# A change to a kernel

A Trainium2 kernel in Tile. Each change is traced through the code before it is run; then its result is given, and at the end why.

## The inputs

From the reference program:

~~~python
D_MODEL = 1024
BATCH = 1
SEQ = 1024
DEPTH = 2
N_A_LAYERS = DEPTH // 2
N_B_LAYERS = DEPTH - N_A_LAYERS
GDN_HEADS = 8
GDN_DK = 128
GDN_DV = 128
GDN_KDIM = GDN_HEADS * GDN_DK
GDN_VDIM = GDN_HEADS * GDN_DV
QKV_DIM = 2 * GDN_KDIM + GDN_VDIM
GDN_PROJ_DIM = QKV_DIM + GDN_VDIM + 2 * GDN_HEADS
CONV_WIDTH = 4
CHUNK = 64
SB_HEADS = 8
SB_DH = D_MODEL // SB_HEADS
SB_DIM = SB_HEADS * SB_DH
Q_BLOCK = 128
D_FF = -(-8 * D_MODEL // (3 * 256)) * 256
EPS = 1e-6
kernel_name = "yoco_gated_deltanet_stick_breaking"
_drawn_inputs = setup_inputs
def setup_inputs(seed: int = 0) -> dict:
    key = jax.random.key(seed)
    ks = jax.random.split(key, 17)
    f32 = jnp.float32
    def dense(k, shape, fan_in, scale=1.0):
        return jax.random.normal(k, shape, f32) * (scale * fan_in ** -0.5)
    def gain(k, shape):
        return 1.0 + 0.02 * jax.random.normal(k, shape, f32)
    out_scale = (2 * DEPTH) ** -0.5
    x = jax.random.normal(ks[0], (BATCH, SEQ, D_MODEL), f32)
    attn_norm = gain(ks[1], (DEPTH, D_MODEL))
    ffn_norm = gain(ks[2], (DEPTH, D_MODEL))
    gdn_w_in = dense(ks[3], (N_A_LAYERS, D_MODEL, GDN_PROJ_DIM), D_MODEL)
    gdn_conv_w = jax.random.normal(ks[4], (N_A_LAYERS, CONV_WIDTH, QKV_DIM), f32) * CONV_WIDTH ** -0.5
    gdn_a_log = jnp.log(jax.random.uniform(ks[5], (N_A_LAYERS, GDN_HEADS), f32, 1.0, 16.0))
    dt = jnp.exp(jax.random.uniform(ks[6], (N_A_LAYERS, GDN_HEADS), f32,
                                    math.log(1e-3), math.log(1e-1)))
    gdn_dt_bias = dt + jnp.log(-jnp.expm1(-dt))
    gdn_o_gain = gain(ks[7], (N_A_LAYERS, GDN_DV))
    gdn_w_out = dense(ks[8], (N_A_LAYERS, GDN_VDIM, D_MODEL), GDN_VDIM, out_scale)
    kv_norm = gain(ks[9], (D_MODEL,))
    w_kv = dense(ks[10], (D_MODEL, 2 * SB_DIM), D_MODEL)
    k_gain = gain(ks[11], (SB_DH,))
    sb_w_q = dense(ks[12], (N_B_LAYERS, D_MODEL, SB_DIM), D_MODEL)
    sb_q_gain = gain(ks[13], (N_B_LAYERS, SB_DH))
    sb_w_out = dense(ks[14], (N_B_LAYERS, SB_DIM, D_MODEL), SB_DIM, out_scale)
    ffn_w_gu = dense(ks[15], (DEPTH, D_MODEL, 2 * D_FF), D_MODEL)
    ffn_w_down = dense(ks[16], (DEPTH, D_FF, D_MODEL), D_FF, out_scale)
    return {"x": x, "attn_norm": attn_norm, "ffn_norm": ffn_norm,
            "gdn_w_in": gdn_w_in, "gdn_conv_w": gdn_conv_w, "gdn_a_log": gdn_a_log,
            "gdn_dt_bias": gdn_dt_bias, "gdn_o_gain": gdn_o_gain, "gdn_w_out": gdn_w_out,
            "kv_norm": kv_norm, "w_kv": w_kv, "k_gain": k_gain,
            "sb_w_q": sb_w_q, "sb_q_gain": sb_q_gain, "sb_w_out": sb_w_out,
            "ffn_w_gu": ffn_w_gu, "ffn_w_down": ffn_w_down}
def setup_inputs(seed=0):
    import zlib
    import numpy as np
    out = dict(_drawn_inputs(seed))
    spreads = {}
    factors = {'attn_norm': 5.203,
     'ffn_norm': 4.965,
     'gdn_o_gain': 8.0,
     'kv_norm': 23.269,
     'k_gain': 22.451,
     'sb_q_gain': 22.782}
    for name, (base, spread) in spreads.items():
        noise = np.random.default_rng([zlib.crc32(name.encode()), seed]).standard_normal(out[name].shape)
        drawn = base * np.exp(spread * noise) if base else spread * noise
        out[name] = __import__('jax').numpy.asarray(drawn.astype(out[name].dtype))
    for name, factor in factors.items():
        out[name] = (out[name] * factor).astype(out[name].dtype)
    return out
~~~

## The kernel

This version passes the check below. Parts that the changes do not touch are left out, as marked.

~~~python
from contextlib import ExitStack
import concourse.bass as bass
import concourse.tile as tile
from concourse import mybir
from concourse.masks import make_identity
from concourse._compat import with_exitstack
F32 = mybir.dt.float32
F32R = mybir.dt.float32r
U8 = mybir.dt.uint8
AF = mybir.ActivationFunctionType
ALU = mybir.AluOpType
AX = mybir.AxisListType
PSUM = bass.MemoryType.PSUM
DRAM = bass.MemoryType.DRAM
P = 128
EPS = 1e-6
@with_exitstack
def yoco_kernel(
    ctx: ExitStack,
    tc: tile.TileContext,
    x: bass.AP,
    attn_norm: bass.AP,
# ... lines 23 to 35 left out
    ffn_w_gu: bass.AP,
    ffn_w_down: bass.AP,
    out: bass.AP,
):
    nc = tc.nc
    act, dve, pool, pe, sp = nc.scalar, nc.vector, nc.gpsimd, nc.tensor, nc.sync
    x2, out2 = x[0], out[0]
    S, D = x2.shape
    NT = S // P
    KT = D // P
    H = gdn_a_log.shape[1]
    CW = gdn_conv_w.shape[1]
    NU = gdn_conv_w.shape[2] // P
    FF = ffn_w_down.shape[1]
    NF = FF // P
    HB = S // 2
    NTH = NT // 2
    DK = P
    def pool_(name, bufs=1, space=None):
        kw = {} if space is None else {"space": space}
        return ctx.enter_context(tc.tile_pool(name=name, bufs=bufs, **kw))
    cpool = pool_("cpool")
# ... lines 58 to 61 left out
    def u_tile():
        return pu.tile([P, HB], F32, tag="u", name="ups")
    def i_tile(shape=(P, 4, P)):
        return pi.tile(list(shape), F32, tag="i", name="ips")
    def n_tile(shape=(P, S)):
        return main.tile(list(shape), F32, tag="n", name="n", bufs=4)
    def x_tile(dt=F32R):
        return main.tile([P, HB], dt, tag="x", name="x", bufs=4 * KT)
    def bc(ap, n=P):
        return ap.unsqueeze(2).broadcast_to([ap.shape[0], ap.shape[1], n])
    ident = cpool.tile([P, P], F32, name="ident")
    make_identity(nc, ident)
    ones = cpool.tile([P, 1], F32, name="ones")
    pool.memset(ones, 1.0)
    mhalf = cpool.tile([P, 4], F32, name="mhalf")
# ... lines 77 to 94 left out
    convc = cpool.tile([P, NR1], F32, name="convc")
    gains = cpool.tile([P, NR2], F32, name="gains")
    dve.tensor_copy(convc, vps[:, 0, :NR1])
    dve.tensor_copy(gains, vps[:, 1, :NR2])
    def gain_cols(i, j, n):
        return gains[:, offs[i] + j * n : offs[i] + (j + 1) * n]
# ... lines 101 to 103 left out
    g_k = gain_cols(4, 0, 1)
    og_half = cpool.tile([P, 1], F32, name="og_half")
    dve.tensor_scalar(og_half, gain_cols(3, 0, 1), 0.5, None, op0=ALU.mult)
    g_q = cpool.tile([P, 1], F32, name="g_q")
    dve.tensor_scalar(g_q, gain_cols(5, 0, 1), float(P) ** -0.5, None, op0=ALU.mult)
    def split(raw, tag, bufs, shape=None, where=None):
        shape = list(raw.shape) if shape is None else shape
        where = main if where is None else where
        hi = where.tile(shape, F32R, tag=tag, name=tag + "h", bufs=bufs)
        lo = where.tile(shape, F32R, tag=tag, name=tag + "l", bufs=bufs)
        act.copy(hi, raw)
        dve.tensor_tensor(lo, raw, hi, op=ALU.subtract)
        return hi, lo
    def raw_tile(shape):
        return main.tile(shape, F32, tag="raw", name="raw", bufs=2)
    def col_unit(w2, c0, gain=None):
        raw = raw_tile([P, KT, P])
        sp.dma_start(raw, w2[:, c0 : c0 + P].rearrange("(kt p) c -> p kt c", p=P))
        if gain is not None:
            pool.tensor_tensor(raw, raw, bc(gain), op=ALU.mult)
        return split(raw, "w", 4)
    def row_unit(w2, r, tag, bufs, where):
        raw = raw_tile([P, D])
        sp.dma_start(raw, w2[r * P : (r + 1) * P, :])
        return split(raw, tag, bufs, where=where)
    def proj_steps(xT, w, take, m=P):
        wh, wl = w
        for hf in range(2):
            o = u_tile()[:m]
            for kt in range(KT):
                xh, xl = xT[hf][kt]
                pe.matmul(o, wh[:, kt, :m], xh, start=kt == 0, stop=False)
                pe.matmul(o, wh[:, kt, :m], xl, start=False, stop=False)
                pe.matmul(o, wl[:, kt, :m], xh, start=False, stop=kt == KT - 1)
                yield 642
            take(hf, slice(hf * HB, (hf + 1) * HB), o)
    class Lookahead:
        def __init__(self, units, load):
            self.todo, self.load, self.ready = list(units), load, []
            self.fill(2)
        def fill(self, n):
            while len(self.ready) < n and self.todo:
                self.ready.append(self.load(self.todo.pop(0)))
        def get(self):
            w = self.ready.pop(0)
            self.fill(1)
            return w
    def run(gen):
        for _ in gen:
            pass
    def proj(*args, **kw):
        run(proj_steps(*args, **kw))
    def merge(*streams):
        streams = [[g, max(total, 1), 0] for g, total in streams]
        while streams:
            st = min(streams, key=lambda v: v[2] / v[1])
            try:
                st[2] += next(st[0])
            except StopIteration:
                streams.remove(st)
    class Norm:
        def __init__(self, gain):
            self.gain, self.xT, self.hn = gain, [], []
        def tile(self, ht):
            n = n_tile()
            ss = main.tile([P, 1], F32, tag="nss", name="nss", bufs=4)
            act.activation(n, ht, AF.Square, accum_out=ss)
            pool.tensor_scalar(ss, ss, 1.0 / D, EPS, op0=ALU.mult, op1=ALU.add)
            pool.tensor_tensor(ss, ss, mhalf[:, 0:1], op=ALU.pow)
            dve.tensor_scalar(n, ht, ss, None, op0=ALU.mult)
            self.hn.append(n)
            if len(self.hn) == NTH:
                self.half()
        def half(self):
            part = []
            for kt in range(KT):
                ps = i_tile()
                for j in range(NTH):
                    pe.transpose(ps[:, j, :], self.hn[j][:, kt * P : (kt + 1) * P], ident)
                xh, xl = x_tile(), x_tile()
                psf = ps.rearrange("p a b -> p (a b)")
                if self.gain is None:
                    act.copy(xh, psf)
                    dve.tensor_tensor(xl, psf, xh, op=ALU.subtract)
                else:
                    g = self.gain[:, kt : kt + 1]
                    act.activation(xh, psf, AF.Copy, scale=g)
                    dve.scalar_tensor_tensor(xl, psf, g, xh, op0=ALU.mult, op1=ALU.subtract)
                part.append((xh, xl))
            self.xT.append(part)
            self.hn = []
# ... lines 195 to 210 left out
    def load_rows(src):
        acc = []
        for t in range(NT):
            acc.append([x_tile(F32) for _ in range(2)])
            for nh in range(2):
                sp.dma_start(acc[t][nh], src[t * P : (t + 1) * P, nh * HB : (nh + 1) * HB])
        return acc
    def out_group(oT, w2, heads, put):
        hid, ws = [], []
        for hd in heads:
            raw = raw_tile([P, S])
            sp.dma_start(raw, oT[hd])
            parts = []
            for hf in range(2):
                src = raw[:, hf * HB : (hf + 1) * HB]
                ah, al = x_tile(), x_tile()
                act.copy(ah, src)
                dve.tensor_tensor(al, src, ah, op=ALU.subtract)
                parts.append((ah, al))
            hid.append(parts)
            ws.append(row_unit(w2, hd, "w", 4, main))
        return down_steps(hid, ws, put)
    def add_into(acc):
        def put(t, nh, ps):
            dve.tensor_tensor(acc[t][nh], acc[t][nh], ps, op=ALU.add)
        return put
    def h_tiles(hp):
        return [hp.tile([P, D], F32, tag="h", name="h", bufs=NT) for _ in range(NT)]
    def final_put(acc, h, done):
        def put(t, nh, ps):
            ns = slice(nh * HB, (nh + 1) * HB)
            dve.tensor_tensor(h[t][:, ns], acc[t][nh] if acc is not None else h[t][:, ns], ps, op=ALU.add)
            if nh == 1:
                done(t, h[t])
        return put
    def ffn(h, xT, w_gu, w_down, hp, done):
        f = 0
        while f < NF:
            n = 3 if (NF - f) % 3 == 0 or NF - f > 4 else 2
            hid = []
            for i in range(f, f + n):
                sg = n_tile()
                parts = []
                def gate(hf, sl, ps):
                    act.activation(sg[:, sl], ps, AF.Silu)
                def up(hf, sl, ps):
                    s = sg[:, sl]
                    dve.tensor_tensor(s, s, ps, op=ALU.mult)
                    ah = hp.tile([P, HB], F32R, tag="hid", name="hidh", bufs=18)
                    al = hp.tile([P, HB], F32R, tag="hid", name="hidl", bufs=18)
                    act.copy(ah, s)
                    dve.tensor_tensor(al, s, ah, op=ALU.subtract)
                    parts.append((ah, al))
# ... lines 264 to 269 left out
    with tc.tile_pool(name="xin", bufs=1) as xp:
        norm = Norm(g_attn[0])
        for t in range(NT):
            ht = xp.tile([P, D], F32, tag="h", name="h", bufs=NT)
            sp.dma_start(ht, x2[t * P : (t + 1) * P, :])
            norm.tile(ht)
        xT = norm.xT
    oT0 = dpool.tile([H, P, S], F32, name="oT0")
    gcd = dpool.tile([H, S], F32, name="gcd")
    with tc.tile_pool(name="gdn", bufs=1) as gp:
        def block_mask(b, lo, hi, cols):
            mf = n_tile((P, P))
            pool.memset(mf, 0.0)
            v = mf.rearrange("p (j r) -> p j r", r=2 * b)[:, :, cols]
            n = v.shape[2]
            pool.memset(v, 1.0)
            pool.affine_select(out=v, in_=v, pattern=[[-2 * b, P // (2 * b)], [0, n]], base=-lo,
                               channel_multiplier=1, compare_op=ALU.is_ge, fill=0.0)
            pool.affine_select(out=v, in_=v, pattern=[[2 * b, P // (2 * b)], [0, n]], base=hi,
                               channel_multiplier=-1, compare_op=ALU.is_ge, fill=0.0)
            return mf
        def low_mask(b):
            m8 = gp.tile([P, P], U8, name=f"mlow{b}")
            dve.tensor_copy(m8, block_mask(b, b, 2 * b - 1, slice(0, b)))
            return m8
        def up_mask(b):
            m8 = gp.tile([P, P], U8, name=f"mup{b}")
            dve.tensor_copy(m8, block_mask(b, 0, b - 1, slice(b, 2 * b)))
            return m8
        BB = 16
        NB = P // BB
        mdiag = gp.tile([P, NB, BB], F32, name="mdiag")
        dve.tensor_copy(mdiag.rearrange("p a b -> p (a b)"), block_mask(BB // 2, 0, BB - 1, slice(0, BB)))
        eye = gp.tile([P, BB], F32, name="eye")
# ... lines 304 to 307 left out
        pool.affine_select(out=e127, in_=e127, pattern=[[0, P]], base=-(P - 1), channel_multiplier=1,
                           compare_op=ALU.is_ge, fill=0.0)
# ... lines 310 to 317 left out
        al8 = gp.tile([64, 2], F32, name="al8")
# ... lines 319 to 326 left out
        rows = n_tile((64, S))
        pool.memset(rows, 0.0)
        sp1 = n_tile((64, S))
        def gates(hf, sl, ps):
            act.activation(rows[0:H, sl], ps[0:H], AF.Tanh, scale=0.5)
            act.activation(sp1[A8, sl], ps[A8], AF.Identity, bias=al8[A8, 1:2])
        proj(xT, ab_w, gates, m=64)
# ... lines 334 to 336 left out
        act.activation(sp2, sp2, AF.Exp, scale=-1.0)
# ... lines 338 to 340 left out
        dve.tensor_tensor_scan(rows[A8], cmask[A8], sp1[A8], 0.0, op0=ALU.mult, op1=ALU.add)
# ... lines 342 to 348 left out
        def col_tile(nm):
            return gp.tile([P, NT, H], F32, name=nm)
# ... lines 351 to 361 left out
        def conv_take(u):
            xr = n_tile((P, S + CW - 1))
            y = gp.tile([P, S], F32, tag="y", name="y", bufs=7)
            w = [convc[:, j * NU + u : j * NU + u + 1] for j in range(CW)]
            def take(hf, sl, ps):
                if hf == 0:
                    pool.memset(xr[:, 0 : CW - 1], 0.0)
                act.copy(xr[:, CW - 1 + sl.start : CW - 1 + sl.stop], ps)
                ys = y[:, sl]
                dve.tensor_scalar(ys, xr[:, sl], w[0], None, op0=ALU.mult)
                for j in range(1, CW):
                    dve.scalar_tensor_tensor(ys, xr[:, j + sl.start : j + sl.stop], w[j], ys, op0=ALU.mult, op1=ALU.add)
                th = half("tmp", 3).rearrange("p a b -> p (a b)")
                act.activation(th, ys, AF.Tanh, scale=0.5)
                dve.scalar_tensor_tensor(ys, th, 1.0, ys, op0=ALU.add, op1=ALU.mult)
            return y, take
        def z_take():
            sz = [half("sz", 3).rearrange("p a b -> p (a b)") for _ in range(2)]
            def take(hf, sl, ps):
                act.activation(sz[hf], ps, AF.Tanh, scale=0.5)
                dve.scalar_tensor_tensor(sz[hf], sz[hf], 1.0, ps, op0=ALU.add, op1=ALU.mult)
            return sz, take
        def half(tag, bufs=2):
            return gp.tile([P, 4, P], F32, tag=tag, name=tag, bufs=bufs)
        def small(tag, bufs=4):
            return gp.tile([P, 4], F32, tag=tag, name=tag, bufs=bufs)
        def transpose4(src):
            ps = i_tile()
            for j in range(4):
                pe.transpose(ps[:, j, :], src(j), ident)
            return ps
        def mm4(lhs, rhs):
            ps = i_tile()
            for j in range(4):
                pe.matmul(ps[:, j, :], lhs[:, j, :], rhs[:, j, :], start=True, stop=True)
            return ps
        def mbc(m):
            return m.unsqueeze(1).broadcast_to([P, 4, P])
        ys, st = {}, {}
        def prep_steps(hd, hf):
            yk, yv, yq = (ys[hd, n] for n in "kvq")
            cs = slice(4 * hf, 4 * hf + 4)
            fs = slice(hf * HB, (hf + 1) * HB)
            def hv(t):
                return t[:, fs].rearrange("p (a b) -> p a b", b=P)
            k4, v4, q4 = hv(yk), hv(yv), hv(yq)
            gb = half("gb", 2)
            sp.dma_start(gb.rearrange("p a b -> p (a b)"), gcd[hd, fs].partition_broadcast(P))
            df = half("tmp", 3)
            dve.tensor_tensor(df, gb, bc(gcc[:, cs, hd]), op=ALU.subtract)
            a = half("a")
            pool.affine_select(out=a, in_=df, pattern=[[0, 4], [-1, P]], base=-1, channel_multiplier=1,
                               compare_op=ALU.is_ge, fill=30000.0)
            act.activation(a, a, AF.Exp, scale=-1.0)
            et = half("et")
            pool.affine_select(out=et, in_=df, pattern=[[0, 4], [1, P]], base=0, channel_multiplier=-1,
                               compare_op=ALU.is_ge, fill=-30000.0)
            act.activation(et, et, AF.Exp)
            act.activation(gb, gb, AF.Exp)
            yield 1
            kps = transpose4(lambda j: k4[:, j, :])
            sq = half("tmp", 3)
            act.activation(sq, kps, AF.Square)
            kd = half("kd")
            dve.tensor_tensor(kd, kps, bc(ekd[:, cs, hd]), op=ALU.mult)
            rk, r2, bp, bg = small("rk"), small("r2"), small("bp"), small("bg")
            dve.tensor_reduce(rk, sq, axis=AX.X, op=ALU.add)
            dve.tensor_scalar(rk, rk, 4.0 * EPS, None, op0=ALU.add)
            dve.reciprocal(r2, rk)
            dve.tensor_tensor(bp, r2, nb[:, cs, hd], op=ALU.mult)
            dve.tensor_tensor(bg, r2, nbeg[:, cs, hd], op=ALU.mult)
            pool.tensor_tensor(rk, rk, mhalf, op=ALU.pow)
            pool.tensor_tensor(rk, rk, hb[:, cs, hd], op=ALU.mult)
            yield 436
            gps = mm4(k4, k4)
            for j in range(4):
                dve.scalar_tensor_tensor(a[:, j, :], gps[:, j, :], bp[:, j : j + 1], a[:, j, :],
                                         op0=ALU.mult, op1=ALU.mult)
            yield 872
            am = half("tmp", 3)
            pool.tensor_tensor(am.rearrange("p a (b j) -> p a b j", j=BB), a.rearrange("p a (b j) -> p a b j", j=BB),
                               mdiag.unsqueeze(1).broadcast_to([P, 4, NB, BB]), op=ALU.mult)
            ad = gp.tile([P, 4, BB], F32, tag="ad", name="ad", bufs=2)
            dve.tensor_reduce(ad, am.rearrange("p a (b j) -> p a j b", j=BB), axis=AX.X, op=ALU.add)
            adv = dpool.tile([P, 4 * BB], F32, tag="adr", name="adr", bufs=2)
            sp.dma_start(adv, ad.rearrange("p a b -> p (a b)"))
            ab = gp.tile([P, BB, 4, BB], F32, tag="ab", name="ab", bufs=2)
            abf = ab.rearrange("p s c j -> p (s c j)")
            for b in range(NB):
                src = adv[b * BB : (b + 1) * BB, :].rearrange("s x -> (s x)")
                sp.dma_start(abf[b * BB : (b + 1) * BB, :], src.partition_broadcast(BB))
            aps = transpose4(lambda j: a[:, j, :])
            at = half("at")
            act.copy(at, aps)
            yield 436
            vps_ = transpose4(lambda j: v4[:, j, :])
            vb = half("vb")
            dve.tensor_tensor(vb, vps_, bc(rk), op=ALU.mult)
            yield 436
            kqps = mm4(k4, q4)
            dve.tensor_tensor(et, kqps, et, op=ALU.mult)
            yield 872
            qd = half("qd")
            pool.tensor_tensor(qd, q4, gb, op=ALU.mult)
            sq2 = half("tmp", 3)
            act.activation(sq2, q4, AF.Square)
            qps = i_tile((P, 4))
            for j in range(4):
                pe.matmul(qps[:, j : j + 1], sq2[:, j, :], ones, start=True, stop=True)
            qe = small("qe")
            dve.tensor_scalar(qe, qps, EPS * DK, 4.0 * EPS * EPS * DK, op0=ALU.mult, op1=ALU.add)
            yield 872
            t16 = gp.tile([P, 4, BB], F32, tag="tc", name="tc", bufs=2)
            pool.tensor_copy(t16, eye.unsqueeze(1).broadcast_to([P, 4, BB]))
            pr = gp.tile([P, 4, BB], F32, tag="pr", name="pr", bufs=2)
            for s_ in range(BB - 1, 0, -1):
                pool.tensor_tensor(pr[:, :, :s_], ab[:, s_, :, :s_], t16[:, :, s_ : s_ + 1].broadcast_to([P, 4, s_]),
                                   op=ALU.mult)
                pool.tensor_tensor(t16[:, :, :s_], t16[:, :, :s_], pr[:, :, :s_], op=ALU.add)
            tm = half("tm", 1)
            pool.tensor_tensor(tm.rearrange("p a (b j) -> p a b j", j=BB), t16.unsqueeze(2).broadcast_to([P, 4, NB, BB]),
                               mdiag.unsqueeze(1).broadcast_to([P, 4, NB, BB]), op=ALU.mult)
            st[hd, hf] = (k4, at, kd, vb, qd, et, bg, qe, tm)
            yield 1
        state = [None]
        def scan_steps(hd, hf):
            k4, at, kd, vb, qd, et, bg, qe, tm = st.pop((hd, hf))
            um = half("um")
            umf, tmf = um.rearrange("p a b -> p (a b)"), tm.rearrange("p a b -> p (a b)")
            dve.transpose(umf, tmf)
# ... lines 492 to 521 left out
            for j in range(4):
# ... lines 523 to 525 left out
                else:
                    rps = i_tile((P, P))
                    pe.matmul(rps, k4[:, j, :], state[0], start=True, stop=True)
                    r = gp.tile([P, P], F32, tag="r", name="r", bufs=2)
                    dve.scalar_tensor_tensor(r, rps, bg[:, j : j + 1], vb[:, j, :], op0=ALU.mult, op1=ALU.add)
                    pe.matmul(ops[:, j, :], qd[:, j, :], state[0], start=True, stop=False)
                    yield 436
                vnps = i_tile((P, P))
                pe.matmul(vnps, um[:, j, :], r, start=True, stop=True)
                vn = gp.tile([P, P], F32, tag="vn", name="vn", bufs=2)
                dve.tensor_copy(vn, vnps)
                yield 218
                if c < NT - 1:
                    sps = i_tile((P, P))
                    pe.matmul(sps, kd[:, j, :], vn, start=True, stop=True)
                    ns = gp.tile([P, P], F32, tag="st", name="st", bufs=2)
                    if state[0] is None:
                        dve.tensor_copy(ns, sps)
                    else:
                        dve.scalar_tensor_tensor(ns, state[0], egl[:, c, hd : hd + 1], sps, op0=ALU.mult, op1=ALU.add)
                pe.matmul(ops[:, j, :], et[:, j, :], vn, start=state[0] is None, stop=True)
                if c < NT - 1:
                    state[0] = ns
                yield 436
            ot = half("ot", 1)
            act.copy(ot, ops)
            sq3 = half("tmp", 3)
            act.activation(sq3, ops, AF.Square)
            ro = small("ro")
            dve.tensor_reduce(ro, sq3, axis=AX.X, op=ALU.add)
            dve.scalar_tensor_tensor(ro, ro, 1.0 / P, qe, op0=ALU.mult, op1=ALU.add)
            pool.tensor_tensor(ro, ro, mhalf, op=ALU.pow)
            dve.tensor_tensor(ot, ot, bc(ro), op=ALU.mult)
            yield 1
            otps = transpose4(lambda j: ot[:, j, :])
            og = half("og", 1)
            ogf = og.rearrange("p a b -> p (a b)")
            dve.scalar_tensor_tensor(ogf, otps.rearrange("p a b -> p (a b)"), og_half, ys[hd, "z"][hf],
                                     op0=ALU.mult, op1=ALU.mult)
            sp.dma_start(oT0[hd, :, hf * HB : (hf + 1) * HB], ogf)
            yield 436
        first = {"q": 0, "k": H, "v": 2 * H, "z": 3 * H}
        units = [(hd, n) for hd in range(H) for n in "kvqz"]
        la = Lookahead(units, lambda u: col_unit(wi, (first[u[1]] + u[0]) * P))
        def unit_steps(n):
            for _ in range(n):
                if not units:
                    return
                hd, nm = units[0]
                units.pop(0)
                w = la.get()
                ys[hd, nm], take = z_take() if nm == "z" else conv_take(first[nm] + hd)
                yield from proj_steps(xT, w, take)
        PREP, SCAN, UNIT = 3900, 9000, 10300
        run(unit_steps(3))
        merge((prep_steps(0, 0), PREP), (unit_steps(2), 2 * UNIT))
        items = [(hd, hf) for hd in range(H) for hf in range(2)]
        groups = [(0, 1), (2, 3), (4, 5), (6, 7)]
        acc = None
        for k, it in enumerate(items):
            streams = [(scan_steps(*it), SCAN)]
            if k + 1 < len(items):
                streams.append((prep_steps(*items[k + 1]), PREP))
            if units:
                streams.append((unit_steps(2), 2 * UNIT))
            else:
                acc = load_rows(x2) if acc is None else acc
                streams.append((out_group(oT0, gdn_w_out[0], groups.pop(0), add_into(acc)), 2 * UNIT))
            merge(*streams)
    def mixer_tail(groups, oT, w2, acc, hp, done):
        h = h_tiles(hp)
        for g in groups[:-1]:
            run(out_group(oT, w2, g, add_into(acc)))
        run(out_group(oT, w2, groups[-1], final_put(acc, h, done)))
        return h
    hsp = dpool.tile([S, D], F32, name="hsp")
    with tc.tile_pool(name="ffn0", bufs=1) as hp:
        norm = Norm(g_ffn[0])
        h = mixer_tail(groups, oT0, gdn_w_out[0], acc, hp, lambda t, ht: norm.tile(ht))
        norm1 = Norm(None)
        def spill(t, ht):
            sp.dma_start(hsp[t * P : (t + 1) * P, :], ht)
            norm1.tile(ht)
        ffn(h, norm.xT, ffn_w_gu[0], ffn_w_down[0], hp, spill)
        xT = norm1.xT
    oT1 = dpool.tile([H, P, S], F32, name="oT1")
    with tc.tile_pool(name="sba", bufs=1) as ap_:
        tc.keep_in_program_order(act.preload_act_table_set("natural_log_exp_and_others"))
        def sb_tile(tag, nm):
            return ap_.tile([P, S], F32R, tag=tag, name=nm, bufs=4 if tag != "v" else 3)
        def head_q(hd):
            hi, lo = sb_tile("q", "qh"), sb_tile("q", "ql")
            ss = ap_.tile([P, NT], F32, tag="ssq", name="ssq", bufs=2)
            def take(hf, sl, ps):
                act.activation(hi[:, sl], ps, AF.Copy, scale=g_q)
                dve.scalar_tensor_tensor(lo[:, sl], ps, g_q, hi[:, sl], op0=ALU.mult, op1=ALU.subtract)
                sq = ap_.tile([P, 4, P], F32, tag="sq", name="sq", bufs=2)
                act.activation(sq.rearrange("p a b -> p (a b)"), ps, AF.Square)
                sps = i_tile((P, 4))
                for j in range(4):
                    pe.matmul(sps[:, j : j + 1], sq[:, j, :], ones, start=True, stop=True)
                s_ = ss[:, 4 * hf : 4 * hf + 4]
                dve.tensor_scalar(s_, sps, 1.0 / P, EPS, op0=ALU.mult, op1=ALU.add)
                pool.tensor_tensor(s_, s_, mhalf, op=ALU.pow)
            qkv[hd, "q"] = (hi, lo, ss)
            yield from proj_steps(xT, la1.get(), take)
        def head_rows(hd, gain, tag):
            f = n_tile()
            hi, lo = sb_tile(tag, tag + "h"), sb_tile(tag, tag + "l")
            qkv[hd, tag] = (hi, lo)
            yield from proj_steps(xT, la1.get(), lambda hf, sl, ps: act.copy(f[:, sl], ps))
            for hf in range(2):
                hs = slice(hf * HB, (hf + 1) * HB)
                tps = i_tile()
                for j in range(4):
                    pe.transpose(tps[:, j, :], f[:, hf * HB + j * P : hf * HB + (j + 1) * P], ident)
                tpf = tps.rearrange("p a b -> p (a b)")
                if gain is None:
                    act.copy(hi[:, hs], tpf)
                    dve.tensor_tensor(lo[:, hs], tpf, hi[:, hs], op=ALU.subtract)
                    yield 436
                    continue
                sq = ap_.tile([P, 4, P], F32, tag="sq", name="sq", bufs=2)
                act.activation(sq, tps, AF.Square)
                ss = ap_.tile([P, 4], F32, tag="ss", name="ss", bufs=4)
                dve.tensor_reduce(ss, sq, axis=AX.X, op=ALU.add)
                pool.tensor_scalar(ss, ss, 1.0 / P, EPS, op0=ALU.mult, op1=ALU.add)
                pool.tensor_tensor(ss, ss, mhalf, op=ALU.pow)
                dve.tensor_tensor(sq, tps, bc(ss), op=ALU.mult)
                yield 436
                t2 = i_tile()
                for j in range(4):
                    pe.transpose(t2[:, j, :], sq[:, j, :], ident)
                t2f = t2.rearrange("p a b -> p (a b)")
                act.activation(hi[:, hs], t2f, AF.Copy, scale=gain)
                dve.scalar_tensor_tensor(lo[:, hs], t2f, gain, hi[:, hs], op0=ALU.mult, op1=ALU.subtract)
                yield 436
        def z_tile(tag):
            return ap_.tile([P, S], F32, tag=tag, name=tag, bufs=3)
        qkv, zs, ats, ofs = {}, {}, {}, {}
        def sb_weights(hd, tb):
            (qh, ql, qs), (kh, kl) = qkv[hd, "q"], qkv[hd, "k"]
            w = (tb + 1) * P
            ts_ = slice(tb * P, (tb + 1) * P)
            z = z_tile("z")
            for s0 in range(0, w, 512):
                n = min(512, w - s0)
                ss_ = slice(s0, s0 + n)
                zps = i_tile((P, 512))
                pe.matmul(zps[:, :n], qh[:, ts_], kh[:, ss_], start=True, stop=False)
                pe.matmul(zps[:, :n], qh[:, ts_], kl[:, ss_], start=False, stop=False)
                pe.matmul(zps[:, :n], ql[:, ts_], kh[:, ss_], start=False, stop=True)
                act.activation(z[:, ss_], zps[:, :n], AF.Copy, scale=qs[:, tb : tb + 1])
                yield 3 * max(107, n * 0.417)
            zd = z[:, ts_]
            pool.affine_select(out=zd, in_=zd, pattern=[[-1, P]], base=-1, channel_multiplier=1,
                               compare_op=ALU.is_ge, fill=-1e30)
            l = z_tile("l")
            act.activation(l[:, :w], z[:, :w], AF.Abs)
            act.activation(l[:, :w], l[:, :w], AF.Exp, scale=-1.0)
            act.activation(l[:, :w], l[:, :w], AF.Ln, bias=1.0)
            dve.scalar_tensor_tensor(l[:, :w], z[:, :w], 0.0, l[:, :w], op0=ALU.max, op1=ALU.add)
            rv = l[:, :w][:, ::-1]
            dve.tensor_tensor_scan(rv, rv, rv, 0.0, op0=ALU.add, op1=ALU.bypass)
            dve.tensor_tensor(z[:, :w], z[:, :w], l[:, :w], op=ALU.subtract)
            act.activation(z[:, :w], z[:, :w], AF.Exp)
            zs[hd, tb] = z
        def sb_transpose(hd, tb):
            pr, b = divmod(tb, 2)
            if b == 0:
                ats[hd, pr] = [ap_.tile([P, NT, 2 * P], F32R, tag="att", name="att" + n, bufs=3) for n in "hl"]
            ath, atl = ats[hd, pr]
            z = zs.pop((hd, tb))
            for j0 in range(0, tb + 1, 4):
                n = min(4, tb + 1 - j0)
                tps = i_tile()
                for j in range(n):
                    pe.transpose(tps[:, j, :], z[:, (j0 + j) * P : (j0 + j + 1) * P], ident)
                o = (slice(None), slice(j0, j0 + n), slice(b * P, (b + 1) * P))
                act.copy(ath[o], tps[:, :n, :])
                dve.tensor_tensor(atl[o], tps[:, :n, :], ath[o], op=ALU.subtract)
                yield 109 * n
        def sb_values(hd, pr):
            vh, vl = qkv[hd, "v"]
            ath, atl = ats.pop((hd, pr))
            if pr == 0:
                ofs[hd] = n_tile()
            of = ofs[hd]
            nj = 2 * pr + 2
            ops = i_tile((P, 2 * P))
            for j in range(nj):
                js = slice(j * P, (j + 1) * P)
                cs = slice(0, 2 * P) if j < nj - 1 else slice(P, 2 * P)
                pe.matmul(ops[:, cs], vh[:, js], ath[:, j, cs], start=j == 0, stop=False)
                pe.matmul(ops[:, cs], vh[:, js], atl[:, j, cs], start=False, stop=False)
                pe.matmul(ops[:, cs], vl[:, js], ath[:, j, cs], start=False, stop=j == nj - 1)
                yield 321
            act.copy(of[:, 2 * pr * P : (2 * pr + 2) * P], ops)
            if pr == NT // 2 - 1:
                sp.dma_start(oT1[hd], of)
        def sb_order():
            LAG = 2
            blocks = [(hd, tb) for hd in range(H) for tb in range(NT)]
            for k in range(len(blocks) + LAG):
                if k < len(blocks):
                    yield blocks[k], sb_weights(*blocks[k])
                if k >= LAG:
                    hd, tb = blocks[k - LAG]
                    yield blocks[min(k, len(blocks) - 1)], sb_transpose(hd, tb)
                    if tb % 2:
                        yield blocks[min(k, len(blocks) - 1)], sb_values(hd, tb // 2)
        order = list(sb_order())
        def sb_steps(hd):
            while order and order[0][0][0] == hd:
                yield from order.pop(0)[1]
        src = {"q": (sb_w_q[0], 0, g_attn[1]), "k": (w_kv, 0, g_kv), "v": (w_kv, H, g_kv)}
        units = [(hd, n) for hd in range(H) for n in "kqv"]
        la1 = Lookahead(units, lambda u: col_unit(src[u[1]][0], (src[u[1]][1] + u[0]) * P, src[u[1]][2]))
        def qkv_steps(hd):
            yield from head_rows(hd, g_k, "k")
            yield from head_q(hd)
            yield from head_rows(hd, None, "v")
        ATT, QKV = 20000, 35000
        run(qkv_steps(0))
        groups = [(0, 1), (2, 3), (4, 5), (6, 7)]
        for hd in range(H):
            if hd + 1 < H:
                merge((sb_steps(hd), ATT), (qkv_steps(hd + 1), QKV))
            else:
                acc = load_rows(hsp)
                def tail():
                    for g in groups[:2]:
                        yield from out_group(oT1, sb_w_out[0], g, add_into(acc))
                merge((sb_steps(hd), ATT), (tail(), 4 * UNIT))
        groups = groups[2:]
    with tc.tile_pool(name="ffn1", bufs=1) as hp:
        norm = Norm(g_ffn[1])
        h = mixer_tail(groups, oT1, sb_w_out[0], acc, hp, lambda t, ht: norm.tile(ht))
        ffn(h, norm.xT, ffn_w_gu[1], ffn_w_down[1], hp,
            lambda t, ht: sp.dma_start(out2[t * P : (t + 1) * P, :], ht))
_INS = ['x', 'attn_norm', 'ffn_norm', 'gdn_w_in', 'gdn_conv_w', 'gdn_a_log', 'gdn_dt_bias', 'gdn_o_gain',
        'gdn_w_out', 'kv_norm', 'w_kv', 'k_gain', 'sb_w_q', 'sb_q_gain', 'sb_w_out', 'ffn_w_gu', 'ffn_w_down']
_OUTS = [((1, 1024, 1024), 'float32')]
def kernel(**inputs):
    import numpy as _np
    import concourse.bacc as _bacc
    import concourse.tile as _tile
    from concourse import mybir as _mybir
    from concourse.bass_utils import run_bass_kernel_spmd as _run
    nc = _bacc.Bacc("TRN2", target_bir_lowering=False, num_devices=1)
    arrays, args = {}, []
    for name in _INS:
        a = _np.ascontiguousarray(inputs[name])
        arrays[f"in_{name}_dram"] = a
        args.append(nc.dram_tensor(f"in_{name}_dram", a.shape, _mybir.dt.from_np(a.dtype), kind="ExternalInput").ap())
    for i, (shape, dtype) in enumerate(_OUTS):
        dt = _mybir.dt.from_np(_np.dtype(dtype))
        args.append(nc.dram_tensor(f"out_{i}_dram", shape, dt, kind="ExternalOutput").ap())
# ... lines 784 to 789 left out
~~~

## The check

Each version is built for the chip and then run in the instruction-level simulator with its race detector on. The run must end, and the outputs must be finite and agree with the reference within bounds. A version can fail by a data race, a semaphore race, a deadlock, NaN or inf, wrong values, a read of memory that it has not written, or a refusal by the build. The simulator fills memory that was never written with NaN and refuses most reads of bytes that still belong to an earlier tile. Tile gives a tile its slot at its first write; tiles of one tag take their slots in the order in which the code first writes them, while other ready work may be reordered; a deadlock over slots is found when the kernel is built.

## Change 1, to the kernel above

~~~diff
--- before.py
+++ after.py
@@ -36,6 +36,7 @@
     ffn_w_gu: bass.AP,
     ffn_w_down: bass.AP,
     out: bass.AP,
+    stop: int = 99,
 ):
     nc = tc.nc
     act, dve, pool, pe, sp = nc.scalar, nc.vector, nc.gpsimd, nc.tensor, nc.sync
@@ -390,6 +391,10 @@
             for j in range(4):
                 pe.transpose(ps[:, j, :], src(j), ident)
             return ps
+        def row_squares(out_, ps):
+            for j in range(4):
+                junk = gp.tile([P, P], F32, tag="junk", name="junk", bufs=2)
+                act.activation(junk, ps[:, j, :], AF.Square, accum_out=out_[:, j : j + 1])
         def mm4(lhs, rhs):
             ps = i_tile()
             for j in range(4):
@@ -420,12 +425,10 @@
             act.activation(gb, gb, AF.Exp)
             yield 1
             kps = transpose4(lambda j: k4[:, j, :])
-            sq = half("tmp", 3)
-            act.activation(sq, kps, AF.Square)
             kd = half("kd")
             dve.tensor_tensor(kd, kps, bc(ekd[:, cs, hd]), op=ALU.mult)
             rk, r2, bp, bg = small("rk"), small("r2"), small("bp"), small("bg")
-            dve.tensor_reduce(rk, sq, axis=AX.X, op=ALU.add)
+            row_squares(rk, kps)
             dve.tensor_scalar(rk, rk, 4.0 * EPS, None, op0=ALU.add)
             dve.reciprocal(r2, rk)
             dve.tensor_tensor(bp, r2, nb[:, cs, hd], op=ALU.mult)
@@ -433,6 +436,7 @@
             pool.tensor_tensor(rk, rk, mhalf, op=ALU.pow)
             pool.tensor_tensor(rk, rk, hb[:, cs, hd], op=ALU.mult)
             yield 436
+            yield gated_out()
             gps = mm4(k4, k4)
             for j in range(4):
                 dve.scalar_tensor_tensor(a[:, j, :], gps[:, j, :], bp[:, j : j + 1], a[:, j, :],
@@ -463,14 +467,11 @@
             yield 872
             qd = half("qd")
             pool.tensor_tensor(qd, q4, gb, op=ALU.mult)
-            sq2 = half("tmp", 3)
-            act.activation(sq2, q4, AF.Square)
-            qps = i_tile((P, 4))
-            for j in range(4):
-                pe.matmul(qps[:, j : j + 1], sq2[:, j, :], ones, start=True, stop=True)
+            qps = transpose4(lambda j: q4[:, j, :])
             qe = small("qe")
-            dve.tensor_scalar(qe, qps, EPS * DK, 4.0 * EPS * EPS * DK, op0=ALU.mult, op1=ALU.add)
-            yield 872
+            row_squares(qe, qps)
+            dve.tensor_scalar(qe, qe, EPS * DK, 4.0 * EPS * EPS * DK, op0=ALU.mult, op1=ALU.add)
+            yield 436
             t16 = gp.tile([P, 4, BB], F32, tag="tc", name="tc", bufs=2)
             pool.tensor_copy(t16, eye.unsqueeze(1).broadcast_to([P, 4, BB]))
             pr = gp.tile([P, 4, BB], F32, tag="pr", name="pr", bufs=2)
@@ -549,21 +550,25 @@
                 yield 436
             ot = half("ot", 1)
             act.copy(ot, ops)
-            sq3 = half("tmp", 3)
-            act.activation(sq3, ops, AF.Square)
             ro = small("ro")
-            dve.tensor_reduce(ro, sq3, axis=AX.X, op=ALU.add)
+            row_squares(ro, ops)
             dve.scalar_tensor_tensor(ro, ro, 1.0 / P, qe, op0=ALU.mult, op1=ALU.add)
             pool.tensor_tensor(ro, ro, mhalf, op=ALU.pow)
             dve.tensor_tensor(ot, ot, bc(ro), op=ALU.mult)
+            pend.append((hd, hf, ot))
             yield 1
+        pend = []
+        def gated_out():
+            if not pend:
+                return 0
+            hd, hf, ot = pend.pop(0)
             otps = transpose4(lambda j: ot[:, j, :])
             og = half("og", 1)
             ogf = og.rearrange("p a b -> p (a b)")
             dve.scalar_tensor_tensor(ogf, otps.rearrange("p a b -> p (a b)"), og_half, ys[hd, "z"][hf],
                                      op0=ALU.mult, op1=ALU.mult)
             sp.dma_start(oT0[hd, :, hf * HB : (hf + 1) * HB], ogf)
-            yield 436
+            return 436
         first = {"q": 0, "k": H, "v": 2 * H, "z": 3 * H}
         units = [(hd, n) for hd in range(H) for n in "kvqz"]
         la = Lookahead(units, lambda u: col_unit(wi, (first[u[1]] + u[0]) * P))
@@ -592,6 +597,7 @@
                 acc = load_rows(x2) if acc is None else acc
                 streams.append((out_group(oT0, gdn_w_out[0], groups.pop(0), add_into(acc)), 2 * UNIT))
             merge(*streams)
+        gated_out()
     def mixer_tail(groups, oT, w2, acc, hp, done):
         h = h_tiles(hp)
         for g in groups[:-1]:
@@ -613,55 +619,82 @@
         tc.keep_in_program_order(act.preload_act_table_set("natural_log_exp_and_others"))
         def sb_tile(tag, nm):
             return ap_.tile([P, S], F32R, tag=tag, name=nm, bufs=4 if tag != "v" else 3)
+        posts, clock = [], [0]
+        def post(delay, fn, *args):
+            posts.append((clock[0] + delay, fn, args))
+        def with_posts(gen):
+            for cost in gen:
+                clock[0] += cost
+                yield cost
+                while posts and posts[0][0] <= clock[0]:
+                    _, fn, args = posts.pop(0)
+                    yield fn(*args)
+            while posts:
+                _, fn, args = posts.pop(0)
+                yield fn(*args)
+        def transpose_half(f, hf):
+            tps = i_tile()
+            for j in range(4):
+                pe.transpose(tps[:, j, :], f[:, hf * HB + j * P : hf * HB + (j + 1) * P], ident)
+            return tps
+        def row_norm(s_, tps):
+            sq = ap_.tile([P, 4, P], F32, tag="sq", name="sq", bufs=2)
+            act.activation(sq, tps, AF.Square)
+            dve.tensor_reduce(s_, sq, axis=AX.X, op=ALU.add)
+            pool.tensor_scalar(s_, s_, 1.0 / P, EPS, op0=ALU.mult, op1=ALU.add)
+            pool.tensor_tensor(s_, s_, mhalf, op=ALU.pow)
         def head_q(hd):
             hi, lo = sb_tile("q", "qh"), sb_tile("q", "ql")
             ss = ap_.tile([P, NT], F32, tag="ssq", name="ssq", bufs=2)
+            f = n_tile()
+            def norm(hf):
+                row_norm(ss[:, 4 * hf : 4 * hf + 4], transpose_half(f, hf))
+                return 436
             def take(hf, sl, ps):
+                act.copy(f[:, sl], ps)
                 act.activation(hi[:, sl], ps, AF.Copy, scale=g_q)
                 dve.scalar_tensor_tensor(lo[:, sl], ps, g_q, hi[:, sl], op0=ALU.mult, op1=ALU.subtract)
-                sq = ap_.tile([P, 4, P], F32, tag="sq", name="sq", bufs=2)
-                act.activation(sq.rearrange("p a b -> p (a b)"), ps, AF.Square)
-                sps = i_tile((P, 4))
-                for j in range(4):
-                    pe.matmul(sps[:, j : j + 1], sq[:, j, :], ones, start=True, stop=True)
-                s_ = ss[:, 4 * hf : 4 * hf + 4]
-                dve.tensor_scalar(s_, sps, 1.0 / P, EPS, op0=ALU.mult, op1=ALU.add)
-                pool.tensor_tensor(s_, s_, mhalf, op=ALU.pow)
+                post(1500, norm, hf)
             qkv[hd, "q"] = (hi, lo, ss)
             yield from proj_steps(xT, la1.get(), take)
-        def head_rows(hd, gain, tag):
+        def head_k(hd):
             f = n_tile()
-            hi, lo = sb_tile(tag, tag + "h"), sb_tile(tag, tag + "l")
-            qkv[hd, tag] = (hi, lo)
-            yield from proj_steps(xT, la1.get(), lambda hf, sl, ps: act.copy(f[:, sl], ps))
-            for hf in range(2):
+            hi, lo = sb_tile("k", "kh"), sb_tile("k", "kl")
+            qkv[hd, "k"] = (hi, lo)
+            def norm(hf):
+                tps = transpose_half(f, hf)
+                ss = ap_.tile([P, 4], F32, tag="ss", name="ss", bufs=4)
+                row_norm(ss, tps)
+                fs = f[:, hf * HB : (hf + 1) * HB].rearrange("p (a b) -> p a b", b=P)
+                dve.tensor_tensor(fs, tps, bc(ss), op=ALU.mult)
+                post(3500, back, hf)
+                return 436
+            def back(hf):
                 hs = slice(hf * HB, (hf + 1) * HB)
-                tps = i_tile()
-                for j in range(4):
-                    pe.transpose(tps[:, j, :], f[:, hf * HB + j * P : hf * HB + (j + 1) * P], ident)
-                tpf = tps.rearrange("p a b -> p (a b)")
-                if gain is None:
-                    act.copy(hi[:, hs], tpf)
-                    dve.tensor_tensor(lo[:, hs], tpf, hi[:, hs], op=ALU.subtract)
-                    yield 436
-                    continue
-                sq = ap_.tile([P, 4, P], F32, tag="sq", name="sq", bufs=2)
-                act.activation(sq, tps, AF.Square)
-                ss = ap_.tile([P, 4], F32, tag="ss", name="ss", bufs=4)
-                dve.tensor_reduce(ss, sq, axis=AX.X, op=ALU.add)
-                pool.tensor_scalar(ss, ss, 1.0 / P, EPS, op0=ALU.mult, op1=ALU.add)
-                pool.tensor_tensor(ss, ss, mhalf, op=ALU.pow)
-                dve.tensor_tensor(sq, tps, bc(ss), op=ALU.mult)
-                yield 436
-                t2 = i_tile()
-                for j in range(4):
-                    pe.transpose(t2[:, j, :], sq[:, j, :], ident)
-                t2f = t2.rearrange("p a b -> p (a b)")
-                act.activation(hi[:, hs], t2f, AF.Copy, scale=gain)
-                dve.scalar_tensor_tensor(lo[:, hs], t2f, gain, hi[:, hs], op0=ALU.mult, op1=ALU.subtract)
-                yield 436
+                tf = transpose_half(f, hf).rearrange("p a b -> p (a b)")
+                act.activation(hi[:, hs], tf, AF.Copy, scale=g_k)
+                dve.scalar_tensor_tensor(lo[:, hs], tf, g_k, hi[:, hs], op0=ALU.mult, op1=ALU.subtract)
+                return 436
+            def take(hf, sl, ps):
+                act.copy(f[:, sl], ps)
+                post(1500, norm, hf)
+            yield from proj_steps(xT, la1.get(), take)
+        def head_v(hd):
+            f = n_tile()
+            hi, lo = sb_tile("v", "vh"), sb_tile("v", "vl")
+            qkv[hd, "v"] = (hi, lo)
+            def rows(hf):
+                hs = slice(hf * HB, (hf + 1) * HB)
+                tf = transpose_half(f, hf).rearrange("p a b -> p (a b)")
+                act.copy(hi[:, hs], tf)
+                dve.tensor_tensor(lo[:, hs], tf, hi[:, hs], op=ALU.subtract)
+                return 436
+            def take(hf, sl, ps):
+                act.copy(f[:, sl], ps)
+                post(1500, rows, hf)
+            yield from proj_steps(xT, la1.get(), take)
         def z_tile(tag):
-            return ap_.tile([P, S], F32, tag=tag, name=tag, bufs=3)
+            return ap_.tile([P, S], F32, tag=tag, name=tag, bufs=3 if tag == "z" else 2)
         qkv, zs, ats, ofs = {}, {}, {}, {}
         def sb_weights(hd, tb):
             (qh, ql, qs), (kh, kl) = qkv[hd, "q"], qkv[hd, "k"]
@@ -693,7 +726,7 @@
         def sb_transpose(hd, tb):
             pr, b = divmod(tb, 2)
             if b == 0:
-                ats[hd, pr] = [ap_.tile([P, NT, 2 * P], F32R, tag="att", name="att" + n, bufs=3) for n in "hl"]
+                ats[hd, pr] = [ap_.tile([P, NT, 2 * P], F32R, tag="att", name="att" + n, bufs=4) for n in "hl"]
             ath, atl = ats[hd, pr]
             z = zs.pop((hd, tb))
             for j0 in range(0, tb + 1, 4):
@@ -724,27 +757,30 @@
             if pr == NT // 2 - 1:
                 sp.dma_start(oT1[hd], of)
         def sb_order():
-            LAG = 2
             blocks = [(hd, tb) for hd in range(H) for tb in range(NT)]
-            for k in range(len(blocks) + LAG):
-                if k < len(blocks):
-                    yield blocks[k], sb_weights(*blocks[k])
-                if k >= LAG:
-                    hd, tb = blocks[k - LAG]
-                    yield blocks[min(k, len(blocks) - 1)], sb_transpose(hd, tb)
-                    if tb % 2:
-                        yield blocks[min(k, len(blocks) - 1)], sb_values(hd, tb // 2)
+            n = len(blocks)
+            for k in range(n + 3):
+                at_ = blocks[min(k, n - 1)][0]
+                if k < n:
+                    yield at_, sb_weights(*blocks[k])
+                if 2 <= k < n + 2:
+                    yield at_, sb_transpose(*blocks[k - 2])
+                if k >= 3 and blocks[k - 3][1] % 2:
+                    hd, tb = blocks[k - 3]
+                    yield at_, sb_values(hd, tb // 2)
         order = list(sb_order())
         def sb_steps(hd):
-            while order and order[0][0][0] == hd:
+            while order and order[0][0] == hd:
                 yield from order.pop(0)[1]
         src = {"q": (sb_w_q[0], 0, g_attn[1]), "k": (w_kv, 0, g_kv), "v": (w_kv, H, g_kv)}
         units = [(hd, n) for hd in range(H) for n in "kqv"]
         la1 = Lookahead(units, lambda u: col_unit(src[u[1]][0], (src[u[1]][1] + u[0]) * P, src[u[1]][2]))
         def qkv_steps(hd):
-            yield from head_rows(hd, g_k, "k")
+            yield from with_posts(head_all(hd))
+        def head_all(hd):
+            yield from head_k(hd)
             yield from head_q(hd)
-            yield from head_rows(hd, None, "v")
+            yield from head_v(hd)
         ATT, QKV = 20000, 35000
         run(qkv_steps(0))
         groups = [(0, 1), (2, 3), (4, 5), (6, 7)]
~~~

### Trace

1. The hunks in the diff's order:
   - `stop: int = 99` is a new parameter.
   - `row_squares` adds tag "junk" (2 × 512 B in `gp`) and writes columns of its `out_` through `accum_out`.
   - `prep_steps`: `rk` comes from `row_squares(rk, kps)`; `yield gated_out()` is inserted; `qe` comes from transposed `q4` instead of a ones matmul.
   - `scan_steps`: `ro` comes from `row_squares(ro, ops)`; its end now does `pend.append((hd, hf, ot))`.
   - `gated_out` takes over the output transpose, tag "og" and the DMA into `oT0`; one call follows the item loop.
   - The attention phase adds `posts`/`with_posts`, splits `head_rows` into `head_k` and `head_v`, and changes `head_q`.
   - Tag "l" goes 3 to 2, tag "att" 3 to 4; `sb_values` lags by 3 instead of 2.

2. `stop`: no shown line reads it, and its default keeps the call valid. Closed.

3. `row_squares`: does `accum_out` start from zero? `Norm.tile` gives it a fresh `ss` with no memset and uses the sum, so it writes a row sum. Each call writes a distinct `out_[:, j : j + 1]` and `j` runs 0..3, so all four columns are defined before the following `dve.tensor_scalar`. ScalarE reads PSUM legally. `kps` is also read by VectorE for `kd`; the Trainium skill makes even two reads of one bank by two engines a collision, and Tile's bank tracking serialises that pair within a tensor.

4. `qe`: `q4[:, j, :]` has channels on partitions and positions on columns. Its transpose has positions on partitions, so the row sum of squares runs over channels, as `sq2.T @ ones` did. The scale and offset are unchanged. `qps` is `[P, 4, P]` fp32, 2048 bytes, one bank. Closed.

5. `gated_out` and its queue. Are all 16 items written? The writer is `sp.dma_start(oT0[hd, :, hf * HB : (hf + 1) * HB], ogf)`, and each call does exactly one `pend.pop(0)`.
   - Before the loop, `prep_steps(0, 0)` calls it with `pend` empty and gets 0.
   - k = 0: `prep_steps` of item 1 calls it after about 437 of 3900 cost units. Scan 0 appends only at its end, so the call finds nothing. Afterwards `pend` is [0].
   - k = 1: prep of item 2 pops 0; scan 1 appends. `pend` is [1].
   - k = 7: prep of item 8 pops 6; scan 7 appends. `pend` is [7].
   - k = 14: prep of item 15 pops 13; scan 14 appends. `pend` is [14].
   - k = 15: `if k + 1 < len(items)` is 16 < 16, false, so no prep runs. Scan 15 appends. `pend` is [14, 15].
   - The single `gated_out()` after the loop pops 14.

   Item 15 is head 7, half 1. Nothing pops it.

6. Could a line not printed drain it? `scan_steps` has omitted lines, but they are unchanged lines of a version that had no `gated_out`, and every new call appears in the diff. So `oT0[7, :, 512:1024]` has no writer. The tile is created by `oT0 = dpool.tile([H, P, S], F32, name="oT0")` with no fill shown, and its other writes are only these DMAs.

7. Who reads that half? Units: 32 in all, 3 + 2 before the loop, then two per trip; k = 13 takes the last. k = 14 pops group (0, 1) and k = 15 pops (2, 3). `mixer_tail(groups, oT0, ...)` gets (4, 5) and (6, 7). For hd = 7, `sp.dma_start(raw, oT[hd])` loads all 1024 columns, then `act.copy(ah, src)` and the subtract use the half with columns 512 to 1023. These are the unwritten bytes, which the simulator holds as NaN.
   `hid` then feeds `down_steps`, which is not printed. NaN already stands in `ah` and `al` before that.

8. Is there a deadlock before this? `ot` has one slot (`half("ot", 1)`). For k = 1..14 the reader of the previous `ot` is traced early in the trip, before the new `act.copy(ot, ops)`. In trip 15 the copy for item 15 is traced before the transpose of item 14's `ot`. The copy must wait for that release. The transpose itself needs item 14's data, an "i" slot and later "og". None of these depends on item 15's `ot`; `ops` merely keeps one "i" slot. Ready work may be moved ahead, so the transpose can run first. The slot count of `pi` is in lines left out, so a cycle is possible but is not shown.

9. "sz" has 3 slots. Head h's z unit has index 4h + 3, so it runs first in trip 2h − 1. `sz[1]` for head h needs the slot of (h−1, half 0), whose delayed reader is the `gated_out` near 11% of that same trip's prep. `sz[1]` is first written near half of the unit stream. Closed.

10. `posts`: `proj_steps` costs 8 × 3 yields... corrected: one yield per `kt`, so 8 × 642 = 5136 per half. The norm for half 0 is due at 6636, its `back` 3500 after it runs, and the take of half 1 comes at 10272. The queue is FIFO, and the final `while posts` drains everything, including posts added during the drain. So every `kh`, `kl`, `vh`, `vl` half is written before `sb_steps` of that head. In `norm`, `fs` overwrites the half of `f` that the transposes have already read; Tile tracks that access.

11. `sb_order`: n = 64, k runs to 66, so transposes cover indices 0..63 and values the odd indices up to 63. Four "att" slots hold two pairs; at k = 10 the pairs (0, 3) and (1, 0) are live, and (0, 2) was read by values at k = 8. Three "z" slots cover the lag of 2. Closed.

12. Space in the attention phase, bytes per partition.
   - `main`: n 4 × 4128 = 16512, x 65536, raw 8192, w 16384, nss 128; 106752.
   - `sba`: q 16384, k 16384, v 12288, att 32768, z 12288, l 8192, sq 4096, ssq 64, ss 128; 102592.
   - Together 209344 of about 212992. Printed constants (`ident` 512, `ones` and `mhalf` 64, `convc` near 384, `gains` near 192, two columns 64) bring it to about 210560. The left-out constants have about 2.4 KB; no overflow is shown.

13. Ranking. The missing drain of item 15 is certain on every schedule: half of head 7's `oT0` is read without a write. A slot cycle on `ot` at build and a space refusal are only possible. The simulator fills never-written DRAM with NaN, so the fault should appear as NaN in `raw`, `ah` and onward into the residual, ahead of any comparison of values. Its cause is the unwritten read, so that label is the nearest alternative. The forecast is failure by NaN.

Verdict before the run: it produces NaN or inf (chance of passing: 3 in 100).

### Result

The version produced NaN or inf.

~~~text
NonfiniteError: oT0_310 has 65536 nan elements, 50%
~~~

## Trying a fix

Steps 5 and 6 found this fault. The message's 65536 NaN elements, 50%, match 128 × 512 of one 128 × 1024 head, item 15's half in `oT0`. The call after the loop must empty `pend`; `posts` already drains with `while`.

~~~diff
--- before.py
+++ after.py
@@ -598,5 +598,6 @@
                 streams.append((out_group(oT0, gdn_w_out[0], groups.pop(0), add_into(acc)), 2 * UNIT))
             merge(*streams)
-        gated_out()
+        while pend:
+            gated_out()
     def mixer_tail(groups, oT, w2, acc, hp, done):
         h = h_tiles(hp)
~~~

The `while` pops items 14 and 15, so all 16 halves are written before `mixer_tail` loads heads 6 and 7. The new call reuses the single "og" slot after item 14's DMA and takes one more "i" slot; no tile size changes. The failing version was built and reached a NaN report, so the late reader of item 14's `ot` did not deadlock it. A fault in the attention phase could still be hidden, since the run stopped earlier. Chance of passing: 90 in 100.

The patched version passed the check.

The pass confirms that emptying `pend` writes the missing half and shows no second fault in the attention phase that the check can see; the patched version was not run on a chip. It cures the fault and keeps every hunk. Both final stores are traced after the last `merge`, outside its interleaving. Another place is the last trip, where a drain before `scan_steps` would store item 14 ahead of item 15's copy into `ot`; that was not run.

## Why change 1 failed

The rule comes from the code: every entry appended to `pend` needs a pop before the bytes that its store writes are read. In the kernel before the change `scan_steps` issued its own store, so no queue could retain an item. A chip would be harmed too: the load takes whatever DRAM holds, and its product with the output weights is added to the residual (not run).

The trace in hindsight. Step 5 decided it by listing `pend` at k = 14 and k = 15; steps 6 and 7 carried it to the unwritten half and its likely reader.

Step 13 is false in its place: "the fault should appear as NaN in `raw`, `ah` and onward". The report names `oT0_310`, the DRAM tile that such a load reads. Step 7's "NaN already stands in `ah` and `al` before that" is likewise not borne out: the run likely ended before either tile was written.

The first result already settled step 8's open cycle on `ot` and step 12's space doubt for the failing version: the build got through and the run began. Step 8 had rested on the left-out slot count of `pi`, step 12 on left-out constants. The patched version still traces item 14's transpose after item 15's copy into `ot`, and it passes, so that order makes no deadlock there either.

To carry over. When a change defers a loop's store into a queue that the next iteration pops, write out the queue for the last two trips and check that every entry left in it is popped before the bytes that its store writes are read.
